# A change to a kernel

A Trainium2 kernel in raw Bass. Each change is traced through the code before it is run; then its result is given, and at the end why.

## The inputs

From the reference program:

~~~python
D_MODEL = 1024
BATCH = 1
SEQ = 256
DEPTH = 2
HEAD_DIM = 64
ATT_HEADS = D_MODEL // HEAD_DIM
ATT_WIDTH = ATT_HEADS * HEAD_DIM
ROT_DIM = HEAD_DIM // 4
ROPE_THETA = 500000.0
DILATED_PATTERNS = ((128, 1), (512, 4), (2048, 16))
MAX_REACH = 2048
Q_BLOCK = 128
SSM_WIDTH = D_MODEL // 2
SSM_GROUP = 16
SSM_GROUPS = SSM_WIDTH // SSM_GROUP
SSM_STATE = 64
POOL_WIDTH = 2 * D_MODEL
POOL_WINDOWS = (2, 4, 8, 16)
POOL_GROUP = POOL_WIDTH // len(POOL_WINDOWS)
EVEN_IN = 4 * ATT_WIDTH + 2 * SSM_WIDTH
EVEN_OUT = ATT_WIDTH + SSM_WIDTH
ODD_IN = 2 * POOL_WIDTH
N_EVEN = (DEPTH + 1) // 2
N_ODD = DEPTH // 2
RMS_EPS = 1e-6
RET_HEAD_DIM = 128
RET_WIDTH = D_MODEL // 2
RET_HEADS = RET_WIDTH // RET_HEAD_DIM
HGRN_HEAD_DIM = 128
HGRN_WIDTH = D_MODEL - RET_WIDTH
HGRN_HEADS = HGRN_WIDTH // HGRN_HEAD_DIM
MIX_WIDTH = RET_WIDTH + HGRN_WIDTH
IN_WIDTHS = [RET_WIDTH] * 4 + [HGRN_WIDTH] * 5
IN_COLS = sum(IN_WIDTHS)
RET_CHUNK = 128
HGRN_CHUNK = 64
ROPE_BASE = 10000.0
def setup_inputs(seed=0):
    out = dict(first_inputs(seed))
    for name, value in second_inputs(seed + 1).items():
        if name != "x":
            out[name + "_2"] = value
    return out
def setup_inputs(seed=0):
    import zlib
    import numpy as np
    out = dict(_drawn_inputs(seed))
    spreads = {}
    factors = {'ssm_a_re': 8.0,
     'ssm_glu_b': 5.917,
     'norm1_g_2': 2.822,
     'ret_norm_g_2': 6.363,
     'hgrn_norm_g_2': 6.573,
     'lower_bounds_2': 8.0,
     'norm2_g_2': 4.292,
     'final_norm_g_2': 2.832}
    for name, (base, spread) in spreads.items():
        noise = np.random.default_rng([zlib.crc32(name.encode()), seed]).standard_normal(out[name].shape)
        drawn = base * np.exp(spread * noise) if base else spread * noise
        out[name] = __import__('jax').numpy.asarray(drawn.astype(out[name].dtype))
    for name, factor in factors.items():
        out[name] = (out[name] * factor).astype(out[name].dtype)
    return out
~~~

## The kernel

This version passes the check below. Parts that the changes do not touch are left out, as marked.

~~~python
from contextlib import ExitStack
import math
from itertools import product
import numpy as np
import concourse.bass as bass
from concourse import mybir
F32 = mybir.dt.float32
F32R = mybir.dt.float32r
U8 = mybir.dt.uint8
ALU = mybir.AluOpType
ACT = mybir.ActivationFunctionType
X = mybir.AxisListType.X
P = 128
S = 256
D = 1024
# ... lines 16 to 60 left out
def constants():
    con = np.zeros((P, NCON), np.float32)
    put = lambda name, a: con.__setitem__((slice(None), slice(*CON[name])), np.asarray(a, np.float32).reshape(P, -1))
# ... lines 64 to 66 left out
    mult = (d <= 128).astype(float) + ((d % 4 == 0) & (d <= 512)) + ((d % 16 == 0) & (d <= 2048))
# ... lines 68 to 105 left out
class Chain:
    def __init__(self, eng, sem):
        self.eng, self.sem, self.n = eng, sem, 0
    def go(self, ins):
        self.n += 1
        ins.then_inc(self.sem, 1)
    def settle(self):
        self.eng.wait_ge(self.sem, self.n)
    def link(self, ins):
        self.go(ins)
        self.settle()
def build(nc, a, out):
    with ExitStack() as ctx:
        def sb(name, shape, dt=F32):
            return ctx.enter_context(nc.sbuf_tensor(name, shape, dt))
        def sem(name):
            return ctx.enter_context(nc.semaphore(name))
        WORK = 17920
        BOARD = WORK + DC * S
        shared = [("ring", [P, RING, SLOT]), ("xs", [P, NT, D]), ("board", [P, BOARD])]
        with ExitStack() as names:
            ring, xs, board = [names.enter_context(nc.sbuf_tensor(n, shape, F32)) for n, shape in shared]
# ... lines 128 to 132 left out
        row = row_half[:, 0:D]
        half_mem = [row_half[:], xs[:].rearrange("p i n -> p (i n)")]
        vec = sb("vec", [P, NVEC])
        con = sb("con", [P, NCON])
        ssq = sb("ssq", [P, NT])
        std = sb("std", [P, NT])
        rstd = sb("rstd", [P, NT])
        DP = [ctx.enter_context(nc.psum_tensor(f"dense{i}", [P, 2, 512], F32)) for i in range(2)]
# ... lines 141 to 174 left out
        bmat = xs[:, 0, :].rearrange("p (t f m) -> p t f m", f=2, t=SSM_TILES)
        cmat = xs[:, 1, :].rearrange("p (f t m) -> p f t m", f=2, t=SSM_TILES)
        within = [xs[:, 1, P * t:P * t + P] for t in range(8)] + [area(16896 + P * t, "p (n) -> p n", n=P) for t in range(8)]
        small = row_half[:, D:D + 256].rearrange("p (n t) -> p n t", n=16)
        rtmp = sb("rtmp", [P, 512])
        whole = rtmp[:].rearrange("p (f n) -> p f n", f=2)
        by_re = area(16896, "p (f t m) -> p f t m", f=2, t=SSM_TILES, m=32)
        by_im = row[:].rearrange("p (f t m) -> p f t m", f=2, t=SSM_TILES)
        steps = row[:].rearrange("p (t b) -> p t b", t=SSM_TILES)
# ... lines 184 to 192 left out
        attT = xs[:].rearrange("p i (c s) -> p (i c) s", s=S)
# ... lines 194 to 201 left out
        PAD = 16
# ... lines 203 to 226 left out
        kdiag = xs[:, 0, :].rearrange("p (h s) -> p h s", h=RH)
        kmix = [xs[:, 0, :], xs[:, 1, :]]
# ... lines 229 to 232 left out
        mix = xs
# ... lines 234 to 236 left out
        at = [0]
# ... lines 238 to 263 left out
        stat = sb("stat", [P, 8, 8])
# ... lines 265 to 296 left out
        unit_done = sem("unit_done")
# ... lines 298 to 325 left out
        def slot_of(u, parts=None):
            _, k, n = units[u]
            of = lambda mem, t, at=0: mem[:, ring_slot(t), at:at + k * n].rearrange("p (k n) -> p k n", k=k)
            if not parts:
                return of(ring, place[u])
            return of(ring_r, high_place[u], SLOT // 2 if high_place[u] == place[u] else 0), of(ring_r, place[u])
# ... lines 332 to 343 left out
        g_lo_done = sem("g_lo_done")
        still_set = sem("still_set")
        small_in = sem("small_in")
        rest_in = sem("rest_in")
        first_half = sem("first_half")
        x_in = [sem(f"x_in{i}") for i in range(NT)]
        vec_in = sem("vec_in")
        bmat_in = sem("bmat_in")
        cmat_in = sem("cmat_in")
        pool_in = sem("pool_in")
        row_in = sem("row_in")
        act_own, dve_own, pool_own = sem("act_own"), sem("dve_own"), sem("pool_own")
        x_ready = sem("x_ready")
        x_half = sem("x_half")
        std_ready = sem("std_ready")
        tile0_ps = sem("tile0_ps")
# ... lines 360 to 365 stand in the diff
        full_hi = sem("full_hi")
        xt_ps = sem("xt_ps")
        xT_ready = sem("xT_ready")
        dense_out = sem("dense_out")
        eps_set = sem("eps_set")
        gated = sem("gated")
        pv_done = sem("pv_done")
        rope_done = sem("rope_done")
        frac_ready = sem("frac_ready")
        phi_ready = sem("phi_ready")
        bpow_ready = sem("bpow_ready")
        cpow_ready = sem("cpow_ready")
        cs_ready = sem("cs_ready")
        bmat_ps = sem("bmat_ps")
        bmat_sb = sem("bmat_sb")
        skip_in = sem("skip_in")
# ... lines 382 to 467 left out
        def _(sp):
# ... lines 469 to 475 left out
            def load(u):
                src, k, n = units[u]
                if free_at(place[u]):
                    sp.wait_ge(unit_done, free_at(place[u]))
# ... lines 480 to 484 left out
            for l in range(2):
# ... lines 486 to 489 left out
                def load_moe(e, j, turn=None):
                    u = MOE[l] + j
                    s = slot_no[u]
                    if turn is not None:
                        sp.wait_ge(unit_done, turn * (6 * TURN_E) + (u - WHEEL + 1))
                    elif j > HALVED:
                        sp.wait_ge(unit_done, u - (WHEEL if j - HALVED > WHEEL else WHEEL + 2) + 1)
                    elif s >= RING:
                        if s == RING:
                            sp.wait_ge(gm_sb, 4 * (l + 1))
                        sp.wait_ge(*((unit_done, OUT2[l] + 1), (rp_ps, RH * (l + 1)), (ho_ps, l + 1), (lg_ps, l + 1))[s - RING])
                    else:
                        sp.wait_ge(unit_done, free_at(place[u]))
# ... lines 503 to 506 left out
                    elif turn is None and e == NE - 1 and j == 5:
# ... lines 508 to 535 left out
            for i in range(NT):
                for b in range(2):
                    half = slice(512 * b, 512 * b + 512)
                    sp.wait_ge(final_done, 2 * i + b + 1)
                    sp.dma_start(out[i * P:(i + 1) * P, half], xs[:, i, half]).then_inc(out_sent, 16)
            sp.wait_ge(out_sent, 16 * 2 * NT)
        @block.gpsimd
        def _(gp):
            own = Chain(gp, pool_own)
            g = nc.gpsimd
            g.memset(rtmp[:, 0:P], 0.0).then_inc(still_set, 1)
# ... lines 547 to 556 left out
            for w, t in enumerate((q_tok, k_tok)):
                gp.wait_ge(dense_out, 3 + 2 * w)
                hv = t.rearrange("p i (h c) -> p i h c", c=HD)
                for i in range(NT):
# ... lines 561 to 563 left out
                    t4 = [rtmp[:, n * P:(n + 1) * P].rearrange("p (h c) -> p h c", c=8) for n in range(4)]
                    own.go(g.tensor_tensor(t4[0], x1, cc, ALU.mult))
                    own.go(g.tensor_tensor(t4[1], x2, ss, ALU.mult))
                    own.go(g.tensor_tensor(t4[2], x2, cc, ALU.mult))
                    own.link(g.tensor_tensor(t4[3], x1, ss, ALU.mult))
                    g.tensor_tensor(x1, t4[0], t4[1], ALU.subtract).then_inc(rope_done, 1)
                    g.tensor_tensor(x2, t4[2], t4[3], ALU.add).then_inc(rope_done, 1)
                    gp.wait_ge(rope_done, 4 * w + 2 * i + 2)
            for n in range(HEADS // 2):
# ... lines 573 to 577 left out
                if n == 3:
                    gp.wait_ge(ssm_done, 1)
                    gp.dma_start(row[:], a["post_norm"][0:1, :].partition_broadcast(P)).then_inc(row_in, 16)
# ... lines 581 to 584 left out
            gp.wait_ge(x_ready, 2)
            gp.dma_start(row[:], a["post_norm"][1:2, :].partition_broadcast(P)).then_inc(row_in, 16)
            gp.wait_ge(x_ready, 4)
            n_rot = 0
            for l in range(2):
                for w, t in enumerate((rq_tok, rk_tok)):
                    gp.wait_ge(dense_out, 26 + 11 * l + (1, 8)[w])
                    hv = t.rearrange("p i (h c) -> p i h c", c=RD)
                    for i in range(NT):
# ... lines 594 to 596 left out
                        t4 = [row[:, n * 256:(n + 1) * 256].rearrange("p (h c) -> p h c", c=64) for n in range(4)]
                        own.go(g.tensor_tensor(t4[0], x1, cc, ALU.mult))
                        own.go(g.tensor_tensor(t4[1], x2, ss, ALU.mult))
                        own.go(g.tensor_tensor(t4[2], x2, cc, ALU.mult))
                        own.link(g.tensor_tensor(t4[3], x1, ss, ALU.mult))
                        g.tensor_tensor(x1, t4[0], t4[1], ALU.subtract).then_inc(rot_done, 1)
                        g.tensor_tensor(x2, t4[2], t4[3], ALU.add).then_inc(rot_done, 1)
                        n_rot += 2
                        gp.wait_ge(rot_done, n_rot)
                gp.wait_ge(sel_ready, l + 1)
                with gp.Fori(0, NE) as e:
                    gp.wait_ge(csel_sb, e + (NE * l + 1))
                    gp.wait_ge(gt_ps, e + ((NE + 1) * l + 1))
                    for i in range(NT):
                        g.tensor_tensor(wsel[:, i], csel[:, i:i + 1, :].to_broadcast([P, 4, CAP]),
                                        aff[:, i, bass.ds(e, 1)].unsqueeze(2).to_broadcast([P, 4, CAP]),
                                        ALU.mult).then_inc(wsel_sb, 1)
            gp.wait_ge(rot_done, n_rot)
            gp.wait_ge(unit_done, MOE[1] + HALVED + 1)
            gp.dma_start(row[:], a["final_norm_g_2"].rearrange("(o n) -> o n", o=1).partition_broadcast(P)).then_inc(row_in, 16)
# ... lines 617 to 622 stand in the diff
            def rms(i, src):
                own.link(s.activation(xs[:, i, :], src, ACT.Square, accum_out=ssq[:, i:i + 1]))
                s.activation(std[:, i:i + 1], ssq[:, i:i + 1], ACT.Sqrt, scale=1.0 / D, bias=eps[:]).then_inc(std_ready, 1)
# ... lines 626 to 648 stand in the diff
                    c = slice(4 * half, 4 * half + 4)
                    act.wait_ge(gained, 2 * (at + i) + half + 1)
                    s.activation(xT_r[:, c, i * P:(i + 1) * P], xs[:].rearrange("p i (c s) -> p c i s", c=DC)[:, c, i, :],
                                 ACT.Copy).then_inc(gain_hi, 1)
            def tok_out(u, dst, lo, scale=1.0, d=None):
                act.wait_ge(unit_done, u + 1)
                s.activation(dst[:, :, lo:lo + 512], DP[u % 2 if d is None else d][:], ACT.Copy, scale=scale).then_inc(dense_out, 1)
            def t_out(u, dst, c0, func=ACT.Copy, d=None):
                act.wait_ge(unit_done, u + 1)
                s.activation(dst[:, c0:c0 + 4, :], DP[u % 2 if d is None else d][:].rearrange("p b (c s) -> p (b c) s", c=2),
                             func).then_inc(dense_out, 1)
            act.wait_ge(vec_in, 16)
            s.activation(small[:, 1, :], vc("log_dt"), ACT.Exp).then_inc(tiny, 1)
            act.wait_ge(tiny, 1)
            s.activation(small[:, 2, :], small[:, 1, :], ACT.Ln).then_inc(tiny, 1)
# ... lines 664 to 699 left out
            def exps(n):
                for h in (2 * n, 2 * n + 1):
                    act.wait_ge(sc_max, 2 * h + 2)
                    e = esc[n % 2][:, h % 2]
                    s.activation(e[:, 0:1, :], e[:, 0:1, :], ACT.Exp, scale=-1.0, bias=nmax[:, h, 0:1],
                                 accum_out=esum[:, h, 0:1]).then_inc(sc_exp, 1)
                    s.activation(e[:, 1:3, :], e[:, 1:3, :], ACT.Exp, scale=-1.0, bias=nmax[:, h, 1:2],
                                 accum_out=esum[:, h, 1:2]).then_inc(sc_exp, 1)
            def high_part(u):
                act.wait_ge(landed[slot_no[u]], 16 * count_in[u])
                if high_place[u] > place[u] and free_at(high_place[u]):
                    act.wait_ge(unit_done, free_at(high_place[u]))
                s.activation(slot_of(u, True)[0], slot_of(u), ACT.Copy).then_inc(hi_done, 1)
            def high_half(u, half):
                if half == 0:
                    act.wait_ge(landed[slot_no[u]], 16 * count_in[u])
                    act.wait_ge(unit_done, free_at(high_place[u]))
                k = slice(4 * half, 4 * half + 4)
# ... lines 718 to 722 left out
            act.wait_ge(unit_done, 1)
            s.activation(u_steps, DP[0][:].rearrange("p z (c b i) -> p (z c) i b", c=2, i=SL), ACT.Copy).then_inc(dense_out, 1)
# ... lines 725 to 762 left out
            act.wait_ge(unit_done, 9)
            for c in range(4):
                s.activation(sg[:, c, :], DP[0][:, c // 2, (c % 2) * S:(c % 2 + 1) * S], ACT.Sigmoid,
                             bias=vc("glu_b", c)).then_inc(dense_out, 1)
# ... lines 767 to 795 left out
            act.wait_ge(mix_lo_done, 2)
            t_out(17, u_rows[0][:, :, PAD:PAD + S], 0)
            pool_high(1)
            high_part(20)
            t_out(18, gT, 0, ACT.Silu)
            pool_high(2)
            for g in range(1, 4):
                high_part(20 + g)
                if g == 2:
                    act.wait_ge(mix_lo_done, 4)
                t_out(18 + g, gT, 4 * g, ACT.Silu)
            for g, more in enumerate(((24, 25), (26,), (27,), ())):
                for u in more:
                    high_part(u)
                act.wait_ge(gated, 4 * (g + 1))
                s.activation(g_hi[:, 4 * g:4 * g + 4, :], gT[:, 4 * g:4 * g + 4, :], ACT.Copy).then_inc(g_hi_done, 1)
# ... lines 812 to 818 stand in the diff
            high_half(FIRST2[0], 1)
            sums_rms(0)
            gain_high(0, 2)
            tile_rms(1)
            high_half(FIRST2[0] + 1, 0)
            sums_rms(1)
            high_half(FIRST2[0] + 1, 1)
            gain_high(1, 2)
            act.wait_ge(lb_diff, 1)
            s.activation(lbt[:, 1, :], lbt[:, 0, :], ACT.Sigmoid).then_inc(lb_sig, 1)
            s.activation(lbt[:, 2, :], lbt[:, 0, :], ACT.Sigmoid, scale=-1.0).then_inc(lb_sig, 1)
            for l in range(2):
                u = FIRST2[l]
                if l:
                    high_part(u + 1)
                    for i in range(NT):
                        for half in range(2):
                            c = slice(4 * half, 4 * half + 4)
                            act.wait_ge(full_ready, 2 * i + half + 1)
                            s.activation(xT_r[:, c, i * P:(i + 1) * P], xs[:].rearrange("p i (c s) -> p c i s", c=DC)[:, c, i, :],
# ... lines 839 to 843 left out
                for d in range(2):
                    high_part(u + 4 + d)
                    act.wait_ge(unit_done, u + d + 3)
                    z = DP[d][:].rearrange("p b (c s) -> p (b c) s", c=2)
                    s.activation(decays[:, 1 - d], z, ACT.Sigmoid).then_inc(dense_out, 1)
                    s.activation(k2[:, d], z, ACT.Sigmoid, scale=-1.0).then_inc(dense_out, 1)
# ... lines 850 to 857 left out
                def plain(n):
# ... lines 859 to 861 left out
                    for tl in range(NT):
# ... lines 863 to 867 left out
                        for at in range(0, P, half):
                            rows, other = slice(at, at + half), slice(at ^ half, (at ^ half) + half)
                            ins = s.activation(pairs[rows, tl, :, other], src[rows, :, other], ACT.Copy)
                        ins.then_inc(lv_plain, 1)
# ... lines 872 to 888 left out
                for j in range(NT):
                    own.link(s.activation(rtmp[:], WB[2 + j][:], ACT.Square, scale=RD ** -0.5,
                                          accum_out=stat[:, 0, j:j + 1]))
                s.activation(stat[:, 1, 0:2], stat[:, 0, 0:2], ACT.Sqrt, scale=1.0 / 512, bias=eps[:]).then_inc(head_std, 1)
# ... lines 893 to 903 left out
                for j in range(NT):
                    for h in range(RH):
                        own.link(s.activation(rtmp[:, 0:P], WB[2 + j][:, h * P:(h + 1) * P], ACT.Square,
                                              accum_out=stat[:, 2, 4 * j + h:4 * j + h + 1]))
                t_out(u + 8, rgT, 0, ACT.Silu, d=0)
                s.activation(stat[:, 3, :], stat[:, 2, :], ACT.Sqrt, scale=1.0 / RD, bias=eps[:]).then_inc(head_std, 1)
                load_sqrt()
                for i in range(NT):
                    act.wait_ge(x_ready, 5 + 6 * l + i)
# ... lines 913 to 915 left out
                for i in range(NT):
                    s.activation(affe[:, i, :], WB[0][:, NE * i:NE * i + NE], ACT.Exp, scale=rstd[:, i:i + 1],
                                 bias=stat[:, 5, i:i + 1], accum_out=stat[:, 6, i:i + 1]).then_inc(lg_exp, 1)
                with act.Fori(0, NE) as e:
                    act.wait_ge(unit_done, e * 6 + (MOE[l] + 4))
# ... lines 921 to 926 left out
                for i in range(NT):
                    at = 6 + 6 * l + 2 * i
                    rms_halves(i, x[:, i, :].rearrange("p (b n) -> p b n", b=2), (x_ready, at + 1), (x_ready, at + 2))
        @block.vector
        def _(dve):
            own = Chain(dve, dve_own)
            v = nc.vector
            tt, ts, stt = v.tensor_tensor, v.tensor_scalar, v.scalar_tensor_tensor
            v.memset(eps[:], EPS).then_inc(eps_set, 1)
            count = {"std": 0, "xt": 0, "hi": 0}
            def inverse(i):
                count["std"] += 1
                dve.wait_ge(std_ready, count["std"])
                own.link(v.reciprocal(rstd[:, i:i + 1], std[:, i:i + 1]))
            def normalise(i):
                inverse(i)
                for b in range(2):
                    half = slice(512 * b, 512 * b + 512)
                    ts(xs[:, i, half], x[:, i, half], rstd[:, i:i + 1], None, ALU.mult).then_inc(xs_ready, 1)
# ... lines 946 to 949 left out
                    g = vc(name)[:, 4 * half:4 * half + 4].unsqueeze(2).to_broadcast([P, 4, P])
                    tt(xT[:, 4 * half:4 * half + 4, i * P:(i + 1) * P],
                       WB[2 * i + half][:].rearrange("p (c s) -> p c s", c=4), g, ALU.mult).then_inc(xT_ready, 1)
            def gain_rows(i, name):
                for half in range(2):
                    count["xt"] += 1
                    dve.wait_ge(xt_ps, count["xt"])
                    c = slice(4 * half, 4 * half + 4)
                    tt(xs[:].rearrange("p i (c s) -> p c i s", c=DC)[:, c, i, :],
                       WB[2 * i + half][:].rearrange("p (c s) -> p c s", c=4),
                       vc(name)[:, c].unsqueeze(2).to_broadcast([P, 4, P]), ALU.mult).then_inc(gained, 1)
            def gain_low(i, low):
                for half in range(2):
                    count["hi"] += 1
                    dve.wait_ge(gain_hi, count["hi"])
# ... lines 965 to 988 stand in the diff
                dve.wait_ge(sum_half, 2)
                normalise(1)
                gain_rows(1, name)
                low_part(SECOND[0], 0)
                gain_low(1, x_lo)
                for n in range(1, 4):
                    low_part(SECOND[0], n)
            def sm(n):
                return small[:, n, :]
            dve.wait_ge(vec_in, 16)
            dve.wait_ge(tiny, 2)
            own.link(tt(sm(3), vc("log_dt"), sm(2), ALU.subtract))
            own.link(stt(sm(3), sm(3), 1.0, sm(1), ALU.add, ALU.mult))
            tt(sm(4), vc("a_re"), sm(3), ALU.mult).then_inc(tiny_v, 1)
            own.link(tt(sm(7), vc("a_im"), sm(3), ALU.mult))
            own.link(ts(sm(10), sm(7), 1.0 / (2 * math.pi), None, ALU.mult))
            own.link(ts(sm(11), sm(10), ROUND, None, ALU.add))
            own.link(ts(sm(11), sm(11), -ROUND, None, ALU.add))
            own.link(stt(sm(12), sm(11), -6.28125, sm(7), ALU.mult, ALU.add))
            own.link(stt(sm(12), sm(11), -(2 * math.pi - 6.28125), sm(12), ALU.mult, ALU.add))
            ts(sm(0), sm(12), 1.0 / (2 * math.pi), None, ALU.mult).then_inc(phi_ready, 1)
            dve.wait_ge(phi_ready, 1)
            own.link(ts(sm(8), sm(0), 0.25, None, ALU.add))
            own.go(ts(sm(10), sm(8), ROUND, None, ALU.add))
            own.link(ts(sm(11), sm(0), ROUND, None, ALU.add))
            own.link(ts(small[:, 10:12, :], small[:, 10:12, :], -ROUND, None, ALU.add))
# ... lines 1015 to 1022 left out
            own.link(stt(sm(5), sm(6), 1.0, sm(5), ALU.add, ALU.mult))
            own.go(tt(sm(1), sm(5), sm(5), ALU.mult))
            dve.wait_ge(tiny, 5)
            own.go(tt(sm(3), sm(5), sm(8), ALU.mult))
            own.link(tt(sm(4), sm(5), sm(9), ALU.mult))
            own.go(tt(sm(2), sm(1), sm(1), ALU.mult))
            over = lambda t: t.unsqueeze(1).unsqueeze(3).to_broadcast([P, 2, SSM_TILES, 32])
            pair = lambda at: bass.AP(tensor=cs.tensor, offset=at, ap=[[BOARD, P], [2048, 2], [P, SSM_TILES], [1, 32]])
            def times(z, re, im):
                own.go(tt(by_re, z, over(re), ALU.mult))
                own.link(tt(by_im, z, over(im), ALU.mult))
            def states(c):
                here = slice(4 * SB * c, 4 * SB * (c + 1))
# ... lines 1036 to 1043 left out
                own.go(tt(st, drive, cosb, ALU.mult))
# ... lines 1045 to 1047 left out
                own.go(tt(by_cos[:, 0, :], st[:, 0, :], by_sin[:, 1, :], ALU.add))
                own.link(tt(by_cos[:, 1, :], st[:, 1, :], by_sin[:, 0, :], ALU.subtract))
                r = steps[:, 4 * c:4 * c + 4, :].rearrange("p t b -> p (t b)")
                for f in range(2):
                    own.go(v.tensor_tensor_scan(st[:, f, :], r, by_cos[:, f, :], 0.0, ALU.mult, ALU.add))
                own.settle()
                own.go(tt(by_cos, st, cosb, ALU.mult))
                own.link(tt(by_sin, st, sinb, ALU.mult))
                tt(st[:, 0, :], by_cos[:, 0, :], by_sin[:, 1, :], ALU.subtract).then_inc(state_ready, 1)
                tt(st[:, 1, :], by_cos[:, 1, :], by_sin[:, 0, :], ALU.add).then_inc(state_ready, 1)
                dve.wait_ge(state_ready, 2 * c + 2)
            def low_part(u, quarter=None):
# ... lines 1060 to 1067 left out
                k = slice(units[u][1] * quarter // 4, units[u][1] * (quarter + 1) // 4)
# ... lines 1069 to 1074 left out
            for i in reversed(range(SL)):
# ... lines 1076 to 1079 left out
                own.go(tt(z[:, 0], by_re[:, 0], by_im[:, 1], ALU.subtract))
                own.link(tt(z[:, 1], by_re[:, 1], by_im[:, 0], ALU.add))
            v.memset(stat[:, 7, 0:1], 0.0).then_inc(bpow_ready, 1)
            own.go(ts(sm(1), sm(3), -1.0, None, ALU.add))
            own.go(tt(sm(10), vc("a_re"), vc("a_re"), ALU.mult))
            own.link(tt(sm(11), vc("a_im"), vc("a_im"), ALU.mult))
            own.link(tt(sm(10), sm(10), sm(11), ALU.add))
            own.link(v.reciprocal(sm(10), sm(10)))
            own.go(tt(sm(11), sm(1), vc("a_re"), ALU.mult))
            own.go(tt(sm(12), sm(4), vc("a_im"), ALU.mult))
            own.go(tt(sm(13), sm(4), vc("a_re"), ALU.mult))
            own.link(tt(sm(14), sm(1), vc("a_im"), ALU.mult))
            own.go(tt(sm(11), sm(11), sm(12), ALU.add))
            own.link(tt(sm(13), sm(13), sm(14), ALU.subtract))
            own.go(tt(sm(11), sm(11), sm(10), ALU.mult))
# ... lines 1095 to 1098 left out
            own.go(tt(z[:, 0], by_re[:, 0], by_im[:, 1], ALU.subtract))
            own.link(stt(z[:, 1], by_im[:, 0], -1.0, by_re[:, 1], ALU.mult, ALU.subtract))
            low_part(3)
            for d in range(1, SL):
                times(z, sm(3), sm(4))
                z = pair(C_AT + 32 * d)
                own.go(tt(z[:, 0], by_re[:, 0], by_im[:, 1], ALU.add))
                own.link(tt(z[:, 1], by_re[:, 1], by_im[:, 0], ALU.subtract))
            v.memset(stat[:, 7, 0:1], 0.0).then_inc(cpow_ready, 1)
            def whole_block(t):
# ... lines 1109 to 1111 left out
                stt(within[t], ident, skip[:, 4 * (t % 4) + t // 4:4 * (t % 4) + t // 4 + 1], WB[2 + t // 4 % 2][:, P * (t % 4):P * (t % 4) + P], ALU.mult,
                    ALU.add).then_inc(within_sb, 1)
# ... lines 1114 to 1118 left out
            own.go(ts(cs[:, 0, :], cs[:, 1, :], 0.25, None, ALU.add))
            own.link(ts(nearest[1], cs[:, 1, :], ROUND, None, ALU.add))
            own.go(ts(nearest[0], cs[:, 0, :], ROUND, None, ALU.add))
            own.link(ts(nearest[1], nearest[1], -ROUND, None, ALU.add))
            own.go(ts(nearest[0], nearest[0], -ROUND, None, ALU.add))
# ... lines 1124 to 1149 left out
            def gated_heads(b):
                both = slice(2 * b, 2 * b + 2)
                dve.wait_ge(dense_out, 13 + b // 2)
# ... lines 1153 to 1155 left out
            def largest(n):
                dve.wait_ge(sc_ps, n + 1)
                e = esc[n % 2]
                for h in range(2):
                    v.tensor_tensor_reduce(e[:, h, 0, :], WB[h][:, 0:P], am[:, 0:P], -1.0, -MASKED,
                                           ALU.add, ALU.min, nmax[:, 2 * n + h, 0:1]).then_inc(sc_max, 1)
                    v.tensor_tensor_reduce(e[:, h, 1:3, :].rearrange("p k n -> p (k n)"), WB[h][:, P:3 * P],
                                           am[:, P:3 * P], -1.0, -MASKED, ALU.add, ALU.min,
# ... lines 1164 to 1170 left out
            for n in range(HEADS // 2):
# ... lines 1172 to 1183 left out
                if n == 1:
                    dve.wait_ge(dense_out, 12)
# ... lines 1186 to 1204 left out
            def pool(g):
                w = WINDOWS[g]
                u_g, here = u_rows[g % 2], slice(PAD, PAD + S)
                dve.wait_ge(dense_out, 18 + g)
                src = u_g
                for k in range(g + 1):
                    dst = sums[k % 2]
                    own.link(tt(dst[:, :, here], src[:, :, here], src[:, :, PAD - (1 << k):PAD + S - (1 << k)], ALU.add))
                    src = dst
                first = src[:, :, PAD:PAD + 8]
                own.link(tt(first, first, cn("pool_fix")[:, 8 * g:8 * g + 8].unsqueeze(1).to_broadcast([P, 4, 8]), ALU.mult))
                stt(u_g[:, :, here], src[:, :, here], 1.0 / w, u_g[:, :, here], ALU.mult, ALU.subtract).then_inc(mixed, 1)
            def pool_low(g):
                dve.wait_ge(mix_sb, 3 + g)
                c = slice(4 * g, 4 * g + 4)
# ... lines 1220 to 1227 left out
            for b in range(2):
                dve.wait_ge(mix_sb, b + 1)
                c = slice(12 + 2 * b, 14 + 2 * b)
                ins = tt(mix_lo[:, c, :], WB[b][:].rearrange("p (c s) -> p c s", c=2), mix_hi[:, c, :].bitcast(F32),
                         ALU.subtract)
            ins.then_inc(mix_lo_done, 1)
# ... lines 1234 to 1241 left out
            low_part(21)
            pool_low(2)
            low_part(22)
            low_part(23)
            for g, more in enumerate(((24, 25), (), (26,), ())):
                for u in more:
                    low_part(u)
                dve.wait_ge(unit_done, 23 + g)
                d = DP[g % 2]
                for c in range(4):
                    ins = stt(gT[:, 4 * g + c, :], d[:, c // 2, (c % 2) * S:(c % 2 + 1) * S], vc("pscale", 4 * g + c),
                              gT[:, 4 * g + c, :], ALU.mult, ALU.mult).then_inc(gated, 1)
                dve.wait_ge(g_hi_done, g + 1)
                c = slice(4 * g, 4 * g + 4)
                tt(g_lo[:, c, :], gT[:, c, :], g_hi[:, c, :].bitcast(F32), ALU.subtract).then_inc(g_lo_done, 1)
            for u in (27, 28, 29):
# ... lines 1258 to 1263 stand in the diff
                dve.wait_ge(x_ready, 3 + i)
                dve.wait_ge(sum_half, 3 + i)
                normalise(i)
                if i == 0:
                    for n in range(2, 4):
                        low_part(FIRST2[0], n)
                gain_rows(i, "n1_0")
                gain_low(i, x_lo2)
            for n in range(1, 4):
                low_part(FIRST2[0] + 1, n)
            tt(lbt[:, 0, :], vc("lb1"), vc("lb0"), ALU.subtract).then_inc(lb_diff, 1)
            v.memset(ones[:], 1.0).then_inc(zero_set, 1)
            dve.wait_ge(masks_in, 16)
            for l in range(2):
                u, DO = FIRST2[l], 26 + 11 * l
                for n in (2, 3):
                    low_part(u + n)
                flat = lambda t: t.rearrange("p h s -> p (h s)")
                for d in range(2):
                    dve.wait_ge(dense_out, DO + 4 + 2 * d)
                    if l == 1:
                        dve.wait_ge(lb_sig, 2)
                        for h in range(RH):
                            own.go(ts(decays[:, 1 - d, h], decays[:, 1 - d, h], lbt[:, 2, h:h + 1], lbt[:, 1, h:h + 1],
                                      ALU.mult, ALU.add))
                            own.go(ts(k2[:, d, h], k2[:, d, h], lbt[:, 2, h:h + 1], None, ALU.mult))
                        own.settle()
                    if d == 1:
                        tt(kdiag, k2[:, 0], k2[:, 1], ALU.add).then_inc(lv_ready, 1)
# ... lines 1293 to 1318 left out
                for n in range(2, LEVELS + 1):
# ... lines 1320 to 1323 left out
                    if n < LEVELS:
                        D0, D1, m = DEC_AT[n - 2], DEC_AT[n - 1], 2 * (RH * S >> (n - 1))
                        own.go(tt(view(D1, [[1, 2 * m // 2]]), view(D0, [[2, m]]), view(D0 + 1, [[2, m]]), ALU.mult))
# ... lines 1327 to 1337 left out
                own.link(v.reciprocal(stat[:, 4, 0:2], stat[:, 1, 0:2]))
                for j in range(NT):
                    ts(mix[:, j, 512:1024], WB[2 + j][:], stat[:, 4, j:j + 1], RD ** -0.5, ALU.mult,
# ... lines 1341 to 1348 left out
                def merge(k):
                    gain, gate = ((f"ret_{l}", rgT), (f"hgrn_{l}", hgT))[k]
                    for b in range(2):
                        dve.wait_ge(gm_ps, 4 * l + 2 * (1 - k) + b + 1)
                        both = slice(4 * k + 2 * b, 4 * k + 2 * b + 2)
                        for c in range(2):
                            own.go(stt(mT[:, 4 * k + 2 * b + c, :], WB[2 * (1 - k) + b][:, c * S:(c + 1) * S],
# ... lines 1356 to 1361 left out
                dve.wait_ge(dense_out, DO + 10)
# ... lines 1363 to 1365 left out
                own.link(v.reciprocal(stat[:, 3, :], stat[:, 3, :]))
                for j in range(NT):
                    tt(mix[:, j, 0:512].rearrange("p (h n) -> p h n", h=RH), WB[2 + j][:].rearrange("p (h n) -> p h n", h=RH),
                       stat[:, 3, 4 * j:4 * j + 4].unsqueeze(2).to_broadcast([P, RH, P]), ALU.mult).then_inc(mix_tok, 1)
                low_part(u + 10, 3)
                dve.wait_ge(dense_out, DO + 11)
                merge(0)
                def add_half(i, b):
                    half = slice(512 * b, 512 * b + 512)
                    tt(x[:, i, half], x[:, i, half], DP[i][:, b, :], ALU.add).then_inc((x_half, x_ready)[b], 1)
                dve.wait_ge(tile0_ps, 3 + l)
                add_half(0, 0)
                add_half(0, 1)
                dve.wait_ge(half_ps, 6 + 2 * l)
# ... lines 1380 to 1383 left out
                dve.wait_ge(unit_done, MOE[l])
# ... lines 1385 to 1388 left out
                own.link(v.tensor_reduce(stat[:, 4, 0:2], WB[0][:, 0:NT * NE].rearrange("p (i e) -> p i e", i=NT), X, ALU.max))
                stt(stat[:, 5, 0:2], stat[:, 4, 0:2], -1.0, rstd[:], ALU.mult, ALU.mult).then_inc(lg_max, 1)
                dve.wait_ge(lg_exp, 2 * (l + 1))
                own.link(v.reciprocal(stat[:, 6, 2:4], stat[:, 6, 0:2]))
                tt(aff, affe, stat[:, 6, 2:4].unsqueeze(2).to_broadcast([P, NT, NE]), ALU.mult).then_inc(aff_sb, 1)
# ... lines 1394 to 1400 left out
                own.link(v.tensor_tensor_scan(rankT, ones[0:NE].to_broadcast([NE, S]), selT, 0.0, ALU.mult, ALU.add))
# ... lines 1402 to 1406 left out
                tt(cselr, csel, rstd[:].unsqueeze(2).to_broadcast([P, NT, CAP]), ALU.mult).then_inc(csel_sb, 1)
# ... lines 1408 to 1419 left out
                def expert_out(e):
                    dve.wait_ge(unit_done, e * 6 + (MOE[l] + 6))
                    v.tensor_copy(ye, WB[3][:, 0:256]).then_inc(ye_sb, 1)
                def choose(e):
                    dve.wait_ge(wsel_sb, e * 2 + 2 * NE * l)
                    for i in range(NT):
                        stt(cselr[:, i, :], cn("slots"), slot[:, i, bass.ds(e, 1)], rstd[:, i:i + 1].to_broadcast([P, CAP]),
# ... lines 1427 to 1445 left out
                for i in range(NT):
                    for b in range(2):
                        dve.wait_ge(*((sc_y, NE * (l + 1)) if i + b else (sc_first, l + 1)))
                        tt(x[:, i, 512 * b:512 * b + 512].rearrange("p (r n) -> p r n", r=2),
                           x[:, i, 512 * b:512 * b + 512].rearrange("p (r n) -> p r n", r=2),
                           DP[b][:, :, 256 * i:256 * i + 256], ALU.add).then_inc(x_ready, 1)
                if l == 0:
                    rows_of = lambda c, i: xs[:].rearrange("p i (c s) -> p c i s", c=DC)[:, c, i, :]
                    for i in range(NT):
                        dve.wait_ge(x_ready, 8 + 2 * i)
                        normalise(i)
                        for half in range(2):
                            count["xt"] += 1
                            dve.wait_ge(xt_ps, count["xt"])
                            c = slice(4 * half, 4 * half + 4)
# ... lines 1461 to 1464 left out
                    for i in range(NT):
                        for half in range(2):
                            c = slice(4 * half, 4 * half + 4)
# ... lines 1468 to 1470 left out
                else:
                    dve.wait_ge(x_ready, 16)
            dve.wait_ge(row_in, 48)
            for i in range(NT):
                inverse(i)
                for b in range(2):
                    half = slice(512 * b, 512 * b + 512)
                    stt(xs[:, i, half], x[:, i, half], rstd[:, i:i + 1], row[:, half], ALU.mult,
                        ALU.mult).then_inc(final_done, 1)
        @block.tensor
        def _(pe):
# ... lines 1482 to 1498 left out
            def token_unit(u, act_T, d, slots=()):
# ... lines 1500 to 1511 left out
                last.then_inc(unit_done, 1)
            def opening_unit(u, low, d, hi_at):
                w = slot_of(u, True)
                arrived(u)
                for i in range(NT):
                    busy(d[:, i, :], ((5, 7), (0, 4))[hi_at // 4][i])
                    rows = slice(i * P, (i + 1) * P)
# ... lines 1519 to 1529 left out
                last.then_inc(unit_done, 1)
            def t_unit(u, act_T, d, slots=()):
# ... lines 1532 to 1545 left out
                last.then_inc(unit_done, 1)
            def rows_unit(u, act_T, first, last_unit, slots=(), late=(), tiles=(0, 1), halfway=None, done=True):
                w = slot_of(u, u in SPLIT)
                arrived(u)
                for at, i in enumerate(tiles):
                    for n in range(2):
                        ahead(slots, 2 * at + n)
                        for k in range(4):
# ... lines 1554 to 1557 left out
                            if u in SPLIT:
                                last = products(DP[i][:, n, :], [t[k][:, i * P:(i + 1) * P] for t in act_T],
                                                [t[:, k, 512 * n:512 * n + 512] for t in w], first and k == 0,
                                                last_unit and k == 3)
                                continue
                            last = mm(DP[i][:, n, :], act_T[k][:, i * P:(i + 1) * P], w[:, k, 512 * n:512 * n + 512],
                                      start=first and k == 0, stop=last_unit and k == 3)
                        if last_unit and n == 0:
                            last.then_inc(half_ps, 1)
                    if i == 0 and last_unit:
                        last.then_inc(tile0_ps, 1)
                if done:
                    last.then_inc(unit_done, 1)
            count = {"xs": 0, "xT": 0, "full": 0}
            def transpose_x(i):
                transpose_rows(xs, i)
            def transpose_rows(rows, i):
                for half in range(2):
                    if rows is xs:
                        count["xs"] += 1
                        pe.wait_ge(xs_ready, count["xs"])
# ... lines 1579 to 1586 left out
            busy(WB[0][:], 16, rtmp[:, 0:P])
# ... lines 1588 to 1600 left out
            def blocks(_):
                pe.wait_ge(dense_out, 1)
                pe.wait_ge(bmat_sb, 2)
                for i in range(SL):
                    for j in range(4):
                        r = slice(32 * j, 32 * j + 32)
# ... lines 1607 to 1660 left out
            def by_token(_):
                pe.wait_ge(yb_sb, 4)
                pe.wait_ge(drive_used, 4)
                for j in range(4):
                    for i in range(SL):
                        r = slice(32 * i, 32 * i + 32)
# ... lines 1667 to 1682 left out
            def scores(n):
# ... lines 1684 to 1687 left out
                for q, cols, keys in ((slice(0, P), slice(0, P), slice(0, P)), (slice(P, S), slice(P, 3 * P), slice(0, S))):
                    for h in range(2):
                        r = slice(64 * h, 64 * h + 64)
# ... lines 1691 to 1700 left out
            def values(n):
                pe.wait_ge(et_sb, 2 * n + 2)
                for i, j, k, start, stop in ((0, 0, 0, True, True), (1, 0, 1, True, False), (1, 1, 2, False, True)):
                    for h in range(2):
                        r, at = slice(64 * h, 64 * h + 64), (2 * n + h) * HD
# ... lines 1706 to 1715 left out
            for half in range(2):
                pe.wait_ge(*((landed[slot_no[0]], 16) if half else (first_half, 16)))
                for c in range(4):
                    if half == 0 and c == 1:
                        b_transposes(0)
                    for k in range(4 * half, 4 * half + 4):
                        last = mm(DP[0][:, c // 2, (c % 2) * S:(c % 2 + 1) * S], w[:, k, c * P:(c + 1) * P], xT[:, k, :],
                                  start=k == 0 and c % 2 == 0, stop=k == DC - 1, skip_group_check=True)
            last.then_inc(unit_done, 1)
            for m in range(1, 11):
                if m > 1:
                    pe.wait_ge(dense_out, read_out[m - 2])
                if m < 7:
# ... lines 1729 to 1732 left out
                    token_unit(m, (x0_hi, x0_lo), DP[m % 2], slots)
                elif m == 7:
                    t_unit(m, (x0_hi, x0_lo), DP[m % 2], [[at(qk_transposes, 2 * c), at(qk_transposes, 2 * c + 1)] for c in range(4)])
                else:
                    if m == 8:
                        pe.wait_ge(yg_lo_done, 1)
                    t_unit(m, (yg_hi, yg_lo) if m == 8 else (x0_hi, x0_lo), DP[m % 2], pair_slots(m))
            pe.wait_ge(gs_lo_done, 1)
            pe.wait_ge(dense_out, 14)
# ... lines 1742 to 1750 left out
            def pooled(_):
                pe.wait_ge(dense_out, 16 + 1)
                for b in range(2):
                    for c in range(2):
                        ch = slice((2 * b + c) * P, (2 * b + c + 1) * P)
# ... lines 1756 to 1759 left out
            for g in range(4):
                if g >= 2:
                    pe.wait_ge(dense_out, 16 + g - 1)
                if g == 1:
                    pe.wait_ge(dense_out, 16)
                if g == 0:
                    opening_unit(14, x_lo, DP[0], 0)
                else:
                    t_unit(14 + g, (xT_r, x_lo), DP[g % 2], [[], [at(pooled, 3)], [], []] if g == 1 else ())
            for g in range(4):
                pe.wait_ge(dense_out, 16 + 4 + g - 1)
                t_unit(18 + g, (xT_r, x_lo), DP[g % 2])
            for g in range(4):
                if g < 2:
                    pe.wait_ge(dense_out, 16 + 8 - 1 + g)
# ... lines 1775 to 1777 left out
                c = slice(4 * g, 4 * g + 4)
                t_unit(22 + g, (mix_hi[:, c, :], mix_lo[:, c, :].rearrange("p c (i s) -> p c i s", i=NT)), DP[g % 2])
# ... lines 1780 to 1789 left out
            for l in range(2):
# ... lines 1791 to 1800 left out
                def level(n):
# ... lines 1802 to 1806 left out
                    elif n >= 2:
                        pe.wait_ge(lv_sb, 2 * (len(PICKED) * l + n - 2))
                    for tl in range(NT):
                        for h in range(RH):
# ... lines 1811 to 1814 left out
                            elif n == LEVELS:
# ... lines 1816 to 1825 left out
                def hgrn_out():
                    pe.wait_ge(lv_plain, LP * (l + 1))
                    for j in range(NT):
                        for h in range(RH):
                            o, c = WB[2 + j][:, h * P:(h + 1) * P], slice(h * P, (h + 1) * P)
# ... lines 1831 to 1851 left out
                def ret_out(h):
                    if h == 0:
                        pe.wait_ge(mix_tok, 4 * l + 2)
                        pe.wait_ge(dense_out, DO + 9)
# ... lines 1856 to 1871 left out
                def rows_half(i, half):
                    pe.wait_ge((x_half, x_ready)[half], ((1 + 2 * l, 5 + 6 * l)[half]) + i)
# ... lines 1874 to 1898 left out
                for n in range(9):
                    if n == 1 and l == 0:
                        pe.wait_ge(dense_out, DO)
# ... lines 1902 to 1904 left out
                    if n >= 2:
                        pe.wait_ge(dense_out, DO + read_out[n - 2])
                    if u + n == FIRST2[0]:
                        opening_unit(u, x_lo2, DP[0], 4)
                        continue
                    if u + n in WHOLE:
                        token_unit(u + n, xs[:].rearrange("p i (c s) -> p c i s", c=DC), DP[n % 2], ahead_of.get(n, ()))
                        continue
                    (token_unit if n in (0, 4, 5, 6) else t_unit)(u + n, (xT_r, x_lo2), DP[n % 2], ahead_of.get(n, ()))
                def bank_read():
                    pe.wait_ge(dense_out, DO + 11)
                pe.wait_ge(dense_out, DO + 10)
# ... lines 1917 to 1928 left out
                yb = [DP[r // 2][:, r % 2, :] for r in range(4)]
# ... lines 1930 to 1957 left out
                def expert(e, j0, turn=None, more=True):
# ... lines 1959 to 1965 left out
                    for j in range(4):
# ... lines 1967 to 1974 left out
                        last.then_inc(unit_done, 1)
# ... lines 1976 to 1988 left out
                    for j in range(2):
# ... lines 1990 to 2003 left out
                        last.then_inc(unit_done, 1)
# ... lines 2005 to 2008 left out
                    for i, r in product(range(NT), range(4)) if more else ((i, r) for r, i in product(range(4), range(NT))):
                        rows = slice(32 * r, 32 * r + 32)
# ... lines 2011 to 2068 left out
~~~

## The check

Each version is built for the chip and then run in the instruction-level simulator with its race detector on. The run must end, and the outputs must be finite and agree with the reference within bounds. A version can fail by a data race, a semaphore race, a deadlock, NaN or inf, wrong values, a read of memory that it has not written, or a refusal by the build. The simulator fills memory that was never written with NaN and refuses most reads of bytes that still belong to an earlier tile.

## Change 1, to the kernel above

~~~diff
--- before.py
+++ after.py
@@ -360,6 +360,7 @@
         half_ps = sem("half_ps")
         xs_ready = sem("xs_ready")
         sum_half = sem("sum_half")
+        squared = sem("squared")
         gain_hi = sem("gain_hi")
         gained = sem("gained")
         full_ready = sem("full_ready")
@@ -617,6 +618,7 @@
         @block.scalar
         def _(act):
             own = Chain(act, act_own)
+            dense_squares = Chain(act, squared)
             s = nc.scalar
             def load_sqrt():
                 own.link(s.activation(warm[:], eps[:], ACT.Sqrt))
@@ -626,23 +628,24 @@
             def norm_between(last, k):
                 load_sqrt()
                 at = 2 * (k - 1)
-                dense_rms = lambda i: rms_halves(i, DP[i], (half_ps, at + i + 1), (tile0_ps, k) if i == 0 else (unit_done, last + 1))
+                dense_rms = lambda i: rms_halves(i, DP[i], (half_ps, at + i + 1), (tile0_ps, k) if i == 0 else (unit_done, last + 1),
+                                                 dense_squares)
                 sum_rms = lambda i: rms_halves(i, x[:, i, :].rearrange("p (b n) -> p b n", b=2), (sum_half, at + i + 1),
                                                (x_ready, at + i + 1))
                 dense_rms(0)
                 sum_rms(0)
                 dense_rms(1)
                 gain_high(0, at)
+                sum_rms(1)
                 high_half(SECOND[k - 1], 0)
-                sum_rms(1)
                 high_half(SECOND[k - 1], 1)
                 gain_high(1, at)
-            def rms_halves(i, of, first, second):
+            def rms_halves(i, of, first, second, squares=own):
                 act.wait_ge(*first)
-                own.link(s.activation(xs[:, i, 0:512], of[:, 0, :], ACT.Square, accum_out=stat[:, 7, 0:1]))
+                squares.link(s.activation(rtmp[:], of[:, 0, :], ACT.Square, accum_out=stat[:, 7, 0:1]))
                 own.go(s.activation(stat[:, 7, 1:2], stat[:, 7, 0:1], ACT.Identity, scale=1.0 / D, bias=eps[:]))
                 act.wait_ge(*second)
-                own.link(s.activation(xs[:, i, 512:1024], of[:, 1, :], ACT.Square, accum_out=ssq[:, i:i + 1]))
+                squares.link(s.activation(rtmp[:], of[:, 1, :], ACT.Square, accum_out=ssq[:, i:i + 1]))
                 s.activation(std[:, i:i + 1], ssq[:, i:i + 1], ACT.Sqrt, scale=1.0 / D, bias=stat[:, 7, 1:2]).then_inc(std_ready, 1)
             def gain_high(i, at):
                 for half in range(2):
@@ -812,7 +815,8 @@
             high_part(28)
             high_part(29)
             load_sqrt()
-            tile_rms = lambda i: rms_halves(i, DP[i], (half_ps, 3 + i), (tile0_ps, 2) if i == 0 else (unit_done, 30))
+            tile_rms = lambda i: rms_halves(i, DP[i], (half_ps, 3 + i), (tile0_ps, 2) if i == 0 else (unit_done, 30),
+                                            dense_squares)
             sums_rms = lambda i: rms_halves(i, x[:, i, :].rearrange("p (b n) -> p b n", b=2), (sum_half, 3 + i), (x_ready, 3 + i))
             tile_rms(0)
             high_half(FIRST2[0], 0)
@@ -965,24 +969,32 @@
                     c = slice(4 * half, 4 * half + 4)
                     tt(low[:, c, i, :], xs[:].rearrange("p i (c s) -> p c i s", c=DC)[:, c, i, :],
                        xT_r[:, c, i * P:(i + 1) * P].bitcast(F32), ALU.subtract).then_inc(xT_ready, 1)
+            def gain_sums(i, b, k):
+                dve.wait_ge(squared, 4 * (k - 1) + 2 * i + b + 1)
+                half = slice(512 * b, 512 * b + 512)
+                ins = tt(xs[:, i, half], DP[i][:, b, :], row[:, half], ALU.mult)
+                if b:
+                    ins.then_inc(dense_out, 1)
+                else:
+                    own.go(ins)
             def add_rows(i, k):
                 inverse(i)
+                dve.wait_ge(dense_out, {1: 14, 2: 24}[k] + i + 1)
                 for b in range(2):
                     half = slice(512 * b, 512 * b + 512)
-                    ins = stt(xs[:, i, half], DP[i][:, b, :], rstd[:, i:i + 1], row[:, half], ALU.mult, ALU.mult)
-                    if b:
-                        ins.then_inc(dense_out, 1)
-                        dve.wait_ge(dense_out, {1: 14, 2: 24}[k] + i + 1)
-                    else:
-                        own.link(ins)
-                    tt(x[:, i, half], x[:, i, half], xs[:, i, half], ALU.add).then_inc((sum_half, x_ready)[b], 1)
+                    stt(x[:, i, half], xs[:, i, half], rstd[:, i:i + 1], x[:, i, half], ALU.mult,
+                        ALU.add).then_inc((sum_half, x_ready)[b], 1)
             def norm_between(name):
                 dve.wait_ge(row_in, 16)
+                for b in range(2):
+                    gain_sums(0, b, 1)
                 add_rows(0, 1)
                 dve.wait_ge(x_ready, 1)
                 dve.wait_ge(sum_half, 1)
                 normalise(0)
                 gain_rows(0, name)
+                for b in range(2):
+                    gain_sums(1, b, 1)
                 add_rows(1, 1)
                 gain_low(0, x_lo)
                 dve.wait_ge(x_ready, 2)
@@ -1258,6 +1270,8 @@
                 low_part(u)
             dve.wait_ge(row_in, 32)
             for i in range(NT):
+                for b in range(2):
+                    gain_sums(i, b, 2)
                 add_rows(i, 2)
                 for n in range(1 if i else 2):
                     low_part(FIRST2[0] + i, n)
~~~

### Trace

1. The hunks, in order.
 - A new semaphore `squared`.
 - ACT gains `dense_squares = Chain(act, squared)`.
 - ACT `norm_between`: `dense_rms` passes that chain, and `sum_rms(1)` moves ahead of `high_half(SECOND[k - 1], 0)`.
 - `rms_halves`: Square scratch moves from `xs[:, i, half]` to `rtmp[:]` ([P, 512]); both Squares link on `squares`, default `own`.
 - `tile_rms` passes `dense_squares`.
 - DVE gains `gain_sums`: DP[i] bank b times `row` into `xs`, with a `dense_out` increment at b=1. `add_rows` becomes one `stt` of xs, rstd and x.
 - DVE `norm_between` and the second loop (k=2) call `gain_sums`.

2. Names. `own` exists when `def rms_halves(..., squares=own)` is evaluated, since `own = Chain(act, act_own)` is the first line of the block. `dense_squares` follows it, and the lambdas look it up later. `rtmp` is made by `sb("rtmp", [P, 512])`, which matches a 512-column half. No SBUF is added.

3. Do the counts on `squared` match? Only dense calls increment it, two each. For k=1, `dense_rms(0)` gives 1, 2 and `dense_rms(1)` gives 3, 4. `tile_rms(0)` gives 5, 6 and `tile_rms(1)` gives 7, 8. The DVE waits are 4*(k-1)+2*i+b+1: 1, 2, 3, 4 for k=1 and 5, 6, 7, 8 for k=2. ACT alone increments, so each value has one meaning. `sum_rms` stays on `own` and does not disturb the count.

4. Is the Identity still complete before the Sqrt reads `stat[:, 7, 1:2]` as bias? Formerly the second `own.link` waited for a count that included it. In a dense call the second Square links on `squared`, so no wait names the Identity. The order on ACT is Identity, Square, wait for that Square's completion, Sqrt. The Trainium skill's PSUM page states that the ScalarE queue is strict FIFO and that engine-attached updates fire on instruction completion. Its VectorE page measures the stale-operand hazard only between two consecutive ops and says that one intervening op or a semaphore removes it. Here both stand between. The Identity's own input, `stat[:, 7, 0:1]`, is written by the first Square, whose link settles first. The value is therefore ordered. `own.n` still counts the Identity, so later settles stay satisfiable.

5. PSUM. Can DVE read DP[i] while ACT or PE is in the same bank? `DP` is [P, 2, 512] fp32, so index b is one 2 KiB bank. `gain_sums(0, 0, 1)` waits squared 1: ACT has finished bank 0 of DP[0], which it entered after `half_ps`. ACT may then square bank 1 while DVE reads bank 0, and these are different banks. For b=1 DVE waits squared 2, after ACT waited `tile0_ps`. For i=1 the values are 3 and 4, the latter behind `unit_done, last + 1`. PE has left each bank in each case.

6. The release of DP[i]. The b=1 product increments `dense_out`; b=0 is only `own.go`. DVE is in order too, so the b=1 completion follows that of b=0. Could another engine's increment meet 15 or 16? Before k=1, DVE itself waited for 14 in `gated_heads`. The next ACT increment comes after unit 14 is done; `opening_unit(14, x_lo, DP[0], 0)` consumes `x_lo`, and `gain_low(1, x_lo)` follows `add_rows(1, 1)`, hence 16. For k=2, squared 5 lies behind ACT's earlier outputs, and 25 and 26 precede `gain_low(1, x_lo2)`, on which the first second-program unit depends. The values stay unambiguous.

7. `add_rows` reads `xs[:, i, half]` in both halves. Half 0 was sent with `own.go`; `inverse(i)` contains `own.link(v.reciprocal(...))`, whose settle includes it. Half 1 is covered by the wait at 14+i+1 or 24+i+1. `rstd` is settled by the same link. Both halves are written under the same view. The arithmetic, xs*rstd + x with xs = DP*row, equals the former x + DP*rstd*row up to rounding.

8. `xs` hazards. `normalise(i)` overwrites xs[:, i] after waiting `x_ready` and `sum_half`, so both `stt` reads are over. `gain_sums(1, b, 1)` touches xs[:, 1] only, while `gain_high(0, at)` and `gain_low(0, x_lo)` read xs[:, 0]. Was xs free at the first write? The replaced Square wrote the same halves once `half_ps` passed; the new write comes later, after the Square linked to that same point, so no earlier claim is made on xs.

9. `row`. `dve.wait_ge(row_in, 16)` precedes the k=1 products and `row_in, 32` those of k=2. The Pool reload waits `x_ready, 2`, which the last `add_rows(1, 1)` op raises after both products have been waited for. The rotation into `row` waits `x_ready, 4`, again after k=2's products.

10. `rtmp` readers and writers. Pool rope uses it and ends on `rope_done`; the scores that feed rows units 12 and 13 consume rotated q and k, so `half_ps` lies behind it. PE's `busy(WB[0][:], 16, rtmp[:, 0:P])` is an opening warm-up, before rope. `opening_unit` calls `busy` without that third argument; its default is in lines left out. The first call passing `rtmp` explicitly gives no sign that the default is it. No use of `whole` is in the printed lines. ACT's repeated scratch writes are each settled by a link, and its later rtmp Squares are on ACT too.

11. Does moving `sum_rms(1)` earlier create a cycle? It waits for `sum_half` at+2 and `x_ready` at+2, from DVE `add_rows(1, 1)`. That needs `gain_rows(0)`, squared 4 and the third `std_ready`: ACT issued `dense_rms(1)` already. DVE's `low_part(SECOND[0], 0)`, which needs the high part, comes after `gain_rows(1)`, later than `add_rows(1, 1)`. PE's transpose of tile 0 cannot need the complete high part, because `high_half(..., 1)` already stood behind `sum_rms(1)`. `gain_high(0, at)` is fed by `gain_rows(0)`. Nothing closes a ring.
 For k=2, DVE tile 1 waits squared 7; `tile_rms(1)` follows `gain_high(0, 2)`, fed by DVE's tile 0 work. `std_ready` order stays dense 0, sum 0, dense 1, sum 1, matching the four `inverse` calls.

12. Operand legality. The new `tt` has one PSUM and one SBUF input, fp32 output to SBUF. The new `stt` reads two SBUF tensors from partition 0, so no quadrant mismatch arises.

13. No fault is found. The riskiest new access is the Sqrt's read of `stat[:, 7, 1:2]`, closed by the wait in `squares.link` on the Square queued behind the Identity. Next is scratch in `rtmp`. The forecast is a pass.

Verdict before the run: it passes the check (chance of passing: 87 in 100).

### Result

The version passed the check. It also gave the right result on a Trainium2 chip.

## Why change 1 passed

A near version failed with a data race:

~~~text
PsumBankConflict: PSUM bank conflict (core 0): Activation READ(dense0) and the earlier DVE READ(dense0) both use PSUM bank 0, partitions 0-31, and nothing orders them: the earlier instruction is DVE instruction #280 and engine Activation is only synchronized with DVE instructions through #278.
Prior Instruction I-1979 : DVE TensorTensor wait:S[half_ps]>=1 out=[dt.float32@xs_set:[[2048, 128], [1, 512]]] in=[dt.float32@dense0_set:[[1024, 128], [1, 512]], dt.float32@row_half_set:[[2048, 128], [1, 512]]] op=AluOpType.mult  update:S[dve_own]++1
[cut]
~~~

From that version to this one (the hunks that bear on the fault; 3 others are left out):

~~~diff
--- before.py
+++ after.py
@@ -361,4 +361,5 @@
         xs_ready = sem("xs_ready")
         sum_half = sem("sum_half")
+        squared = sem("squared")
         gain_hi = sem("gain_hi")
         gained = sem("gained")
@@ -618,4 +619,5 @@
         def _(act):
             own = Chain(act, act_own)
+            dense_squares = Chain(act, squared)
             s = nc.scalar
             def load_sqrt():
@@ -627,5 +629,6 @@
                 load_sqrt()
                 at = 2 * (k - 1)
-                dense_rms = lambda i: rms_halves(i, DP[i], (half_ps, at + i + 1), (tile0_ps, k) if i == 0 else (unit_done, last + 1))
+                dense_rms = lambda i: rms_halves(i, DP[i], (half_ps, at + i + 1), (tile0_ps, k) if i == 0 else (unit_done, last + 1),
+                                                 dense_squares)
                 sum_rms = lambda i: rms_halves(i, x[:, i, :].rearrange("p (b n) -> p b n", b=2), (sum_half, at + i + 1),
                                                (x_ready, at + i + 1))
@@ -638,10 +641,10 @@
                 high_half(SECOND[k - 1], 1)
                 gain_high(1, at)
-            def rms_halves(i, of, first, second):
+            def rms_halves(i, of, first, second, squares=own):
                 act.wait_ge(*first)
-                own.link(s.activation(rtmp[:], of[:, 0, :], ACT.Square, accum_out=stat[:, 7, 0:1]))
+                squares.link(s.activation(rtmp[:], of[:, 0, :], ACT.Square, accum_out=stat[:, 7, 0:1]))
                 own.go(s.activation(stat[:, 7, 1:2], stat[:, 7, 0:1], ACT.Identity, scale=1.0 / D, bias=eps[:]))
                 act.wait_ge(*second)
-                own.link(s.activation(rtmp[:], of[:, 1, :], ACT.Square, accum_out=ssq[:, i:i + 1]))
+                squares.link(s.activation(rtmp[:], of[:, 1, :], ACT.Square, accum_out=ssq[:, i:i + 1]))
                 s.activation(std[:, i:i + 1], ssq[:, i:i + 1], ACT.Sqrt, scale=1.0 / D, bias=stat[:, 7, 1:2]).then_inc(std_ready, 1)
             def gain_high(i, at):
@@ -813,5 +816,6 @@
             high_part(29)
             load_sqrt()
-            tile_rms = lambda i: rms_halves(i, DP[i], (half_ps, 3 + i), (tile0_ps, 2) if i == 0 else (unit_done, 30))
+            tile_rms = lambda i: rms_halves(i, DP[i], (half_ps, 3 + i), (tile0_ps, 2) if i == 0 else (unit_done, 30),
+                                            dense_squares)
             sums_rms = lambda i: rms_halves(i, x[:, i, :].rearrange("p (b n) -> p b n", b=2), (sum_half, 3 + i), (x_ready, 3 + i))
             tile_rms(0)
@@ -967,10 +971,5 @@
                        xT_r[:, c, i * P:(i + 1) * P].bitcast(F32), ALU.subtract).then_inc(xT_ready, 1)
             def gain_sums(i, b, k):
-                if b == 0:
-                    dve.wait_ge(half_ps, 2 * k - 1 + i)
-                elif i == 0:
-                    dve.wait_ge(tile0_ps, k)
-                else:
-                    dve.wait_ge(unit_done, {1: 14, 2: 30}[k])
+                dve.wait_ge(squared, 4 * (k - 1) + 2 * i + b + 1)
                 half = slice(512 * b, 512 * b + 512)
                 ins = tt(xs[:, i, half], DP[i][:, b, :], row[:, half], ALU.mult)
~~~

The change lets DVE multiply `DP[i]` by `row` without waiting for `std`, so DVE and ACT now both read the same `DP[i]` bank with no data dependency between them. The easiest break is both reading one bank at once. The line that prevents it is `dve.wait_ge(squared, 4 * (k - 1) + 2 * i + b + 1)`: `squared` is raised only by the dense Squares, two per tile, so the product on bank b starts after ACT's Square of that bank has completed.

The near version waited in `gain_sums` for the producer alone: `half_ps`, `tile0_ps` or `unit_done`. ACT's `rms_halves` waits for the same signals. Its message shows a DVE TensorTensor with `wait:S[half_ps]>=1` reading dense0 and an Activation READ of dense0 in bank 0, with "nothing orders them". That Activation is likely the first dense Square.

The rule comes from the PSUM skill page and the message: two engines in one bank and quadrant collide, reads against reads included. In the kernel before the change, `add_rows` read `DP[i]` only after `inverse(i)` had waited for `std_ready`, which follows both Squares.

The trace in hindsight. The forecast was right. Step 5 decided it: squared 1 to 4 for k=1, and step 3's 5 to 8 for k=2, recount correctly and put each DVE read behind ACT's Square of that bank. Step 4's order holds in code: Identity, Square, settle, Sqrt, with `own.n` still counting the Identity. Step 7's cover also holds, since `inverse(i)` settles the b=0 product. Steps 6, 10 and 11 rested partly on left-out lines: other `dense_out` increments, the default argument of `busy`, and PE's order around `SECOND`. The pass settles those doubts for the simulated run, and the chip gave the right result.

To carry over. When a change lets a second engine read a PSUM bank earlier, check that it waits for the other reader's completion and not only for the matmul that both readers wait for.
